# A change to a kernel

A Trainium2 kernel in raw Bass. Each change is traced through the code before it is run; then its result is given, and at the end why.

## The inputs

From the reference program:

~~~python
D_MODEL = 1024
BATCH = 1
SEQ = 2048
DEPTH = 1
DEC_BATCH = 8
DEC_SEQ = 16
PAST_LEN = 256
CHUNK = 64
LEFT_CHUNKS = 8
LEFT_CONTEXT = LEFT_CHUNKS * CHUNK
MIX_WIDTH = D_MODEL
HEAD_DIM = 64
ATT_WIDTH = MIX_WIDTH // 2
RWKV_WIDTH = MIX_WIDTH - ATT_WIDTH
ATT_HEADS = ATT_WIDTH // HEAD_DIM
RWKV_HEADS = RWKV_WIDTH // HEAD_DIM
MAX_REL_DIST = 128
DECAY_LORA = 64
ICLR_LORA = 64
RMS_EPS = 1e-6
GN_EPS = 64e-5
ATT_COLS = 4 * ATT_WIDTH
RWKV_SHIFT_COLS = 3 * RWKV_WIDTH + DECAY_LORA + ICLR_LORA
IN_COLS = ATT_COLS + RWKV_SHIFT_COLS + RWKV_WIDTH
kernel_name = 'hymba_chunkattn_rwkv7_stream_step'
F32 = jnp.float32
_drawn_inputs = setup_inputs
def setup_inputs(seed: int = 0) -> dict:
    key = jax.random.key(seed)
    ks = jax.random.split(key, 24)
    n = lambda i, shape: jax.random.normal(ks[i], shape, F32)
    win = min(LEFT_CONTEXT, PAST_LEN)
    return {
        'x_prompt': n(0, (BATCH, SEQ, D_MODEL)),
        'x_sample': n(1, (DEC_BATCH, DEC_SEQ, D_MODEL)),
        'cache_attn_k': n(2, (DEPTH, DEC_BATCH, ATT_HEADS, win, HEAD_DIM)),
        'cache_attn_v': n(3, (DEPTH, DEC_BATCH, ATT_HEADS, win, HEAD_DIM)),
        'state_rwkv_wkv': 0.1 * n(4, (DEPTH, DEC_BATCH, RWKV_HEADS, HEAD_DIM, HEAD_DIM)),
        'state_rwkv_shift': n(5, (DEPTH, DEC_BATCH, 1, RWKV_SHIFT_COLS)),
        'norm_gain': 1.0 + 0.05 * n(6, (DEPTH, D_MODEL)),
        'w_in': n(7, (DEPTH, D_MODEL, IN_COLS)) * D_MODEL ** -0.5,
        'q_norm_gain': 1.0 + 0.05 * n(8, (DEPTH, HEAD_DIM)),
        'k_norm_gain': 1.0 + 0.05 * n(9, (DEPTH, HEAD_DIM)),
        'rel_pos_bias': 0.1 * n(10, (DEPTH, ATT_HEADS, 2 * MAX_REL_DIST + 1)),
        'shift_mix': jax.random.uniform(ks[11], (DEPTH, RWKV_SHIFT_COLS), F32),
        'decay_base': jax.random.uniform(ks[12], (DEPTH, RWKV_WIDTH), F32, -6.0, -1.0),
        'decay_lora_up': 0.1 * n(13, (DEPTH, DECAY_LORA, RWKV_WIDTH)),
        'iclr_base': 0.1 * n(14, (DEPTH, RWKV_WIDTH)),
        'iclr_lora_up': n(15, (DEPTH, ICLR_LORA, RWKV_WIDTH)) * ICLR_LORA ** -0.5,
        'key_remove_scale': 0.85 + 0.05 * n(16, (DEPTH, RWKV_WIDTH)),
        'key_iclr_scale': 1.0 + 0.05 * n(17, (DEPTH, RWKV_WIDTH)),
        'bonus_scale': 0.1 * n(18, (DEPTH, RWKV_HEADS, HEAD_DIM)),
        'out_norm_gain': 1.0 + 0.05 * n(19, (DEPTH, RWKV_WIDTH)),
        'out_norm_bias': 0.01 * n(20, (DEPTH, RWKV_WIDTH)),
        'w_out': n(21, (DEPTH, MIX_WIDTH, D_MODEL)) * MIX_WIDTH ** -0.5,
    }
def setup_inputs(seed=0):
    import zlib
    import numpy as np
    out = dict(_drawn_inputs(seed))
    spreads = {}
    factors = {'q_norm_gain': 8.0, 'rel_pos_bias': 8.0, 'out_norm_gain': 3.085, 'out_norm_bias': 23.124}
    for name, (base, spread) in spreads.items():
        noise = np.random.default_rng([zlib.crc32(name.encode()), seed]).standard_normal(out[name].shape)
        drawn = base * np.exp(spread * noise) if base else spread * noise
        out[name] = __import__('jax').numpy.asarray(drawn.astype(out[name].dtype))
    for name, factor in factors.items():
        out[name] = (out[name] * factor).astype(out[name].dtype)
    return out
~~~

## The kernel

This version passes the check below. Parts that the changes do not touch are left out, as marked.

~~~python
import math
from contextlib import ExitStack
import concourse.bass as bass
from concourse import mybir
F32 = mybir.dt.float32
F32R = mybir.dt.float32r
ACT = mybir.ActivationFunctionType
ALU = mybir.AluOpType
AX_X = mybir.AxisListType.X
P = 128
D = 1024
KT = D // P
HD = 64
H = 8
PAIRS = H // 2
AW = H * HD
TILES = 16
DEC = TILES
NS, SL = 8, 16
# ... lines 20 to 25 left out
CH = 64
# ... lines 27 to 29 left out
SHIFT_COLS = 3 * AW + 128
ACT_TABLES = "natural_log_exp_and_others"
def wait(eng, sem, value):
    if isinstance(value, int) and value <= 0:
        return
    eng.wait_ge(sem, value)
# ... lines 36 to 53 left out
AT_SPARE = AT_W + 4 * D - AW - P
SHIFT_W0, GT = 4, 4
SIZES = (4, 4, 3, 3, 3)
XS_BLOCKS, V_BLOCKS = (0, 1, 2, 3, 4, 5, 6, 7, 12), (8, 9, 10, 11)
XS_TILES = len(XS_BLOCKS)
def shift_units():
# ... lines 60 to 75 stand in the diff
        self.base = (nc.sbuf_base + 31) // 32 * 32
        ctx.enter_context(nc.sbuf_tensor("slab", [P, SHARED_W], F32))
        def sem(name):
            return ctx.enter_context(nc.semaphore("n_" + name))
        self.shift_w_hi, self.shift_w_lo, self.shift_x_hi, self.shift_x_lo = (sem("shift_" + n) for n in ("w_hi", "w_lo", "x_hi", "x_lo"))
        self.shift_w_loaded, self.shift_x_loaded = [sem(f"shift_w_loaded{i}") for i in range(2)], sem("shift_x_loaded")
        self.xs_loaded, self.params_loaded = [sem(f"xs_loaded{i}") for i in range(2)], sem("params_loaded")
        self.gate_w_loaded, self.gate_x_loaded = [[sem(f"{n}{i}") for i in range(2)] for n in ("gate_w_loaded", "gate_x_loaded")]
        self.gate_w_hi, self.gate_w_lo = sem("gate_w_hi"), sem("gate_w_lo")
        self.gate_x_hi, self.gate_x_lo = sem("gate_x_hi"), sem("gate_x_lo")
        self.out_w_loaded, self.out_w_hi, self.out_w_lo = [sem(f"out_w_loaded{i}") for i in range(4)], sem("out_w_hi"), sem("out_w_lo")
        self.g_loaded, self.o_loaded = [[sem(f"{n}{i}") for i in range(2)] for n in ("g_loaded", "o_loaded")]
# ... lines 88 to 93 stand in the diff
        self.shift_x = self.place("shift_x", [P, 4, KT, P], AT_XT)
        self.shift_w_first = [self.place("shift_w_" + n, [P, SHIFT_W0, KT, P], AT_W + i * SHIFT_W0 * D, F32R) for i, n in enumerate(("hi", "lo"))]
        self.shift_x_first = [self.place("shift_x_" + n, [P, KT, GT, P], AT_X + (2 * i + 1) * GT * D, F32R) for i, n in enumerate(("hi", "lo"))]
        self.xs = [self.place(f"xs{i}", [P, XS_TILES, P], w) for i, w in enumerate((AT_XS0, AT_XS1))]
        self.consts, self.params = self.place("consts", [P, CONST_W], AT_CONSTS), self.place("params", [P, PARAMS_W], AT_PARAMS)
        self.gate_w = [self.place("gate_w_" + n, [P, 2, KT, AW], AT_X + i * KT * D, F32R) for i, n in enumerate(("hi", "lo"))]
        self.gate_x = [self.place("gate_x_" + n, [P, KT, P], AT_GATE_X + i * D, F32R) for i, n in enumerate(("hi", "lo"))]
        self.out_w = [self.place("out_w_" + n, [P, KT, D], AT_X + i * KT * D, F32R) for i, n in enumerate(("hi", "lo"))]
        self.z_gate, self.z_att, self.z = ([self.place(f"{n}{i}", [P, 2, AW], AT_TEMP + (2 * m + i) * D) for i in range(2)]
                                           for m, n in enumerate(("z_gate", "z_att", "z")))
# ... lines 104 to 108 left out
def attention_phase(nc, io, shared):
    with ExitStack() as ctx:
        def sb(name, shape, dt=F32):
            return ctx.enter_context(nc.sbuf_tensor("a_" + name, shape, dt))
        held = []
        def sem(name):
            held.append(ctx.enter_context(nc.semaphore("a_" + name)))
            return held[-1]
        def bank(name, n=1):
            return ctx.enter_context(nc.psum_tensor("a_ps_" + name, [P, n * 512], F32))
        QKV = 3 * AW
# ... lines 120 to 122 left out
        def at(name, shape, word, dt=F32):
            return shared.place("a_" + name, shape, word, dt)
        w_hi, w_lo = (at(n, [P, KT, QKV], AT_X + i * KT * QKV, F32R) for i, n in enumerate(("w_hi", "w_lo")))
        x_tok = at("x", [P, D], AT_XT)
        xT = [at(f"xT{i}", [P, KT, P], word) for i, word in enumerate((AT_RAW, AT_RAW + D, AT_XT + D))]
        x_hi, x_lo = ([sb(f"x_{n}0", [P, KT, P], F32R), at(f"x_{n}1", [P, KT, P], AT_XT + (2 + i) * D, F32R)]
                      for i, n in enumerate(("hi", "lo")))
        stage = at("stage", [P, 3 * QKV], AT_TEMP)
# ... lines 131 to 136 left out
        qk, qk_sq_out = at("qk", [P, 2, AW], AT_TEMP + 3 * QKV), at("qk_sq", [P, AW], AT_TEMP + 3 * QKV + 2 * AW)
# ... lines 138 to 159 left out
        w_hi_ready, w_lo_ready = sem("w_hi_ready"), sem("w_lo_ready")
# ... lines 161 to 163 left out
        x_hi_ready, x_lo_ready = sem("x_hi_ready"), sem("x_lo_ready")
# ... lines 165 to 173 left out
        k_stored, v_stored, new_stored = shared.k_stored, shared.v_stored, shared.new_stored
# ... lines 175 to 184 left out
        def _(sp):
# ... lines 186 to 198 left out
            def load_w(k):
                wait(sp, w_lo_ready, k - RAWS + 1)
# ... lines 201 to 204 left out
            def store_kv(t):
                rows = slice((t - 12) * P, (t - 11) * P)
# ... lines 207 to 210 left out
                sp.dma_start(io["v_prompt_new"][0, 0, :, rows, :].rearrange("h s d -> s h d"),
                             v[:, t % RING, :].rearrange("p (h d) -> p h d", h=H)).then_inc(v_stored, 16)
# ... lines 213 to 215 left out
            def load_for_projection():
                sp.wait_ge(xT_stored, 16 * (TILES + 1))
                sp.dma_start(shared.raw[0][:].rearrange("p k n -> p (k n)"), io["w_shift"][0]).then_inc(shared.shift_w_loaded[0], 16)
                sp.wait_ge(x_sumsq, DEC + 1)
                sp.wait_ge(proj_ready, 3 * TILES)
# ... lines 221 to 272 left out
        def _(pool):
# ... lines 274 to 278 left out
            def split_lo(n):
                pool.wait_ge(x_hi_ready, n + 1)
                wait(pool, proj_ready, 3 * (n - 1))
                nc.gpsimd.tensor_tensor(x_lo[n % 2][:], xT[n % 3][:], x_hi[n % 2][:].bitcast(F32), ALU.subtract).then_inc(x_lo_ready, 1)
            def norm_x(n):
                pool.wait_ge(row_loaded, 16 * (n + 1))
                pool.wait_ge(x_lo_ready, n + 1)
# ... lines 286 to 297 left out
            pool.wait_ge(x_lo_ready, 1)
# ... lines 299 to 302 left out
            nc.gpsimd.tensor_tensor(old_bias[:, :, FAR:OLD], old_bias[:, :, FAR:OLD], far, ALU.subtract).then_inc(bias_less, 1)
            nc.gpsimd.tensor_tensor(new_bias[:], new_bias[:], far, ALU.subtract).then_inc(bias_less, 1)
# ... lines 305 to 460 left out
        def _(dve):
# ... lines 462 to 503 left out
            def split_shift_w():
                dve.wait_ge(shared.shift_w_hi, 1)
                nc.vector.tensor_tensor(shared.shift_w_first[1][:, 0], shared.raw[0][:], shared.shift_w_first[0][:, 0].bitcast(F32),
                                        ALU.subtract).then_inc(shared.shift_w_lo, 1)
            def split_shift_x(k):
                dve.wait_ge(shared.shift_x_hi, k + 1)
                nc.vector.tensor_tensor(shared.shift_x_first[1][:, k], shared.shift_x[:, :, k, :], shared.shift_x_first[0][:, k].bitcast(F32),
                                        ALU.subtract).then_inc(shared.shift_x_lo, 1)
# ... lines 512 to 540 left out
        def _(pe):
            def first_projection():
                pe.wait_ge(x_hi_ready, 1)
                pe.wait_ge(x_lo_ready, 1)
                for k in range(KT):
                    pe.wait_ge(w_lo_ready, k + 1)
# ... lines 547 to 552 left out
            def projection(n):
                for g in range(3):
                    for k in range(KT):
                        for i, (a, w) in enumerate(((x_hi, w_hi), (x_hi, w_lo), (x_lo, w_hi))):
                            if k == 0 and i == 0:
                                if g == 0:
                                    pe.wait_ge(x_hi_ready, n + 1)
                                    pe.wait_ge(x_lo_ready, n + 1)
# ... lines 561 to 596 left out
            def turn_probs(t, c):
# ... lines 598 to 604 left out
                pe.wait_ge(new_biased, min(s + 2, NP * TILES))
# ... lines 606 to 621 left out
            def turn_o(t):
                pe.wait_ge(oT_ready, t + 1)
                pe.wait_ge(qkT_ready, min(2 * (t + 2), 2 * DEC) + 2)
                wait(pe, out_ready, t if t == TILES - 1 else 0)
# ... lines 626 to 687 left out
PARAMS += [("lora", AW), ("out_norm", 2 * AW // 2)]
PARAM_AT, PARAMS_W = {}, 0
# ... lines 690 to 692 left out
CONST_AT, CONST_W = {}, 0
# ... lines 694 to 696 left out
SHIFT_TILES = SHIFT_COLS // P
def rwkv_projection_phase(nc, io, shared):
    with ExitStack() as ctx:
        def sb(name, shape, dt=F32):
            return ctx.enter_context(nc.sbuf_tensor("j_" + name, shape, dt))
        held = []
        def sem(name):
            held.append(ctx.enter_context(nc.semaphore("j_" + name)))
            return held[-1]
        def at(name, shape, word, dt=F32):
            return shared.place("j_" + name, shape, word, dt)
        W_PARTS = ((0, SHIFT_W0, AT_W), (4, 7, AT_TEMP), (7, SHIFT_TILES, None))
        def weights(n, i):
            parts, tensors = [], []
            for a, b, word in W_PARTS:
                size, name = (b - a) * D, f"w_{n}{a}_"
                t = shared.shift_w_first[i] if a == 0 else sb(name, [P, b - a, KT, P], F32R) if word is None else at(name, [P, b - a, KT, P], word + i * size, F32R)
                parts += [t[:, c] for c in range(b - a)]
                tensors.append(t)
            first = V_BLOCKS[0] - W_PARTS[2][0]
            return parts, tensors[2][:, first:first + len(V_BLOCKS)]
        w_hi, v_w_hi = weights("hi", 0)
# ... lines 719 to 724 stand in the diff
        xs_first, r_consts, r_params = shared.xs, shared.consts, shared.params
        part = [sb(f"part{i}", [P, 1 + GT * P]) for i in range(2)]
        shift_in, rest = sb("shift_in", [P, SHIFT_TILES, 1 + NS]), sb("rest", [P, SHIFT_TILES])
        last_cols = sb("last_cols", [P, SHIFT_TILES, 2 + NS])
        ps = [ctx.enter_context(nc.psum_tensor(f"j_ps{i}", [P, GT * P], F32)) for i in range(2)]
        w_loaded, x_loaded = shared.shift_w_loaded, shared.shift_x_loaded
        w_hi_ready, w_lo_ready = shared.shift_w_hi, shared.shift_w_lo
        mix_loaded, rest_ready, last_zero = sem("mix_loaded"), sem("rest_ready"), sem("last_zero")
        x_hi_ready, x_lo_ready = shared.shift_x_hi, shared.shift_x_lo
# ... lines 734 to 740 stand in the diff
        def tiles_of(g):
            return SIZES[g]
        def first(g):
# ... lines 744 to 769 stand in the diff
            eng.wait_ge(shared.k_stored, 16 * 4)
            eng.wait_ge(shared.v_stored, 16 * 4)
            eng.wait_ge(shared.new_stored, 16 * 4)
        @block.sync
        def _(sp):
            def load_w(b):
                sp.dma_start(w_raw[b % 2][:].rearrange("p k n -> p (k n)"), io["w_shift"][W_ORDER[b]]).then_inc(w_loaded[b % 2], 16)
            def load_x(g):
                n = tiles_of(g)
# ... lines 779 to 781 left out
                wait(sp, shared.gate_w_lo, i)
                sp.dma_start(w_raw[0][:].rearrange("p k n -> p (k n)"), io["w_gate"][i]).then_inc(shared.gate_w_loaded[i % 2], 16)
            def load_xs(t):
                sp.dma_start(xs_first[t][:], io["xs_T"][:, :, t * P:(t + 1) * P].rearrange("c p n -> p c n")).then_inc(shared.xs_loaded[t], 16)
            def v_rows(t, shift):
# ... lines 787 to 814 stand in the diff
                    sp.wait_ge(x_lo_ready, KT)
# ... lines 816 to 822 stand in the diff
                    if g == GROUPS and c == 1:
                        sp.wait_ge(projected[j], i + 1)
# ... lines 825 to 836 stand in the diff
                    if g == GROUPS and c in (2, 3, 5):
                        load_gate_w({2: 2, 3: 3, 5: 4}[c])
                if g == 0:
                    sp.wait_ge(w_lo_ready, SHIFT_TILES)
                if g < GROUPS:
                    sp.wait_ge(x_lo_ready, KT * (g + 2))
                    if g + 2 <= GROUPS:
                        load_x(g + 2)
                    if g == 1:
                        load_gate_w(0)
                        sp.dma_start(w_raw[1][:], io["xT"][0]).then_inc(shared.gate_x_loaded[0], 16)
                    if g == GROUPS - 1:
# ... lines 849 to 857 stand in the diff
            sp.dma_start(io["shift_v_new"][1:1 + NS, :], io["v_raw_sample"][:, SL, :]).then_inc(last_stored, 16)
        @block.gpsimd
        def _(pool):
            nc.gpsimd.memset(last_cols[:], 0.0).then_inc(last_zero, 1)
            nc.gpsimd.memset(v_prev[0:1, :], 0.0).then_inc(v_zero, 1)
            pool.wait_ge(mix_loaded, 16)
            nc.gpsimd.tensor_scalar(rest[:], shift_in[:, :, 0], -1.0, 1.0, ALU.mult, ALU.add).then_inc(rest_ready, 1)
            pool.wait_ge(mix_loaded, 32)
# ... lines 866 to 880 stand in the diff
                act.wait_ge(w_loaded[b % 2], 16 * (b // 2 + 1))
                nc.scalar.activation(w_hi[W_ORDER[b]], w_raw[b % 2][:], ACT.Copy).then_inc(w_hi_ready, 1)
            def split_x(g, k):
                if k == 0:
                    act.wait_ge(x_loaded, 16 * (g + 1))
                    if g > 1:
                        for j in range(2):
                            act.wait_ge(projected[j], done(g - 2, j))
                n = tiles_of(g)
                nc.scalar.activation(x_hi[g % 2][:, k, 0:n, :], xT[:, 0:n, k, :], ACT.Copy).then_inc(x_hi_ready, 1)
            def store(q):
                g, c, a = SHIFT_UNITS[q]
                n = tiles_of(g)
                if c is not None:
                    act.wait_ge(mixed[q % 2], mixes(q) + 1)
                    act.dma_start(io["xs_T"][c, :, first(g) * P:(first(g) + n) * P], out[q % 2][:, 0:n * P]).then_inc(stored[q % 2], 16)
            def split_gate_w(i):
                if i == 0:
                    for j in range(2):
                        act.wait_ge(projected[j], done(GROUPS - 1, j))
                act.wait_ge(shared.gate_w_loaded[i % 2], 16 * (i // 2 + 1))
                nc.scalar.activation(gate_hi[:, 0, 2 * i:2 * i + 2, :], w_raw[0][:].rearrange("p k n -> p (k n)").rearrange("p (k n) -> p k n", k=2),
                                     ACT.Copy).then_inc(shared.gate_w_hi, 1)
            def split_gate_x():
                act.wait_ge(shared.gate_x_loaded[0], 16)
                nc.scalar.activation(gate_x_hi[:], w_raw[1][:], ACT.Copy).then_inc(shared.gate_x_hi, 1)
            for k in range(4, KT):
                split_x(0, k)
# ... lines 909 to 912 left out
            act.wait_ge(last_zero, 1)
            for g in range(GROUPS + 1):
                for q, m, c, a, j, i in units(g):
                    if g == 0 and m < len(AHEAD):
# ... lines 917 to 932 stand in the diff
                        if g == GROUPS:
                            now, before = by_stream(ps[j][:, n:], SL), by_stream(part[j][:, 1 + n:], SL + 1)
                            nc.scalar.activation(before[:, :, 0], shift_in[:, b, 1:], ACT.Copy, scale=share)
                            nc.scalar.activation(before[:, :, 1:], now, ACT.Copy, scale=share)
                            last = nc.scalar.activation(last_cols[:, b, 2:], now[:, :, SL - 1], ACT.Copy)
# ... lines 938 to 947 stand in the diff
        @block.vector
        def _(dve):
            def split_w(b):
                dve.wait_ge(w_hi_ready, b + 1)
                nc.vector.tensor_tensor(w_lo[W_ORDER[b]], w_raw[b % 2][:], w_hi[W_ORDER[b]].bitcast(F32), ALU.subtract).then_inc(w_lo_ready, 1)
            def split_x(g, k):
                n, hi = tiles_of(g), x_hi[g % 2]
                dve.wait_ge(x_hi_ready, KT * g + k + 1)
                nc.vector.tensor_tensor(x_lo[g % 2][:, k, 0:n, :], xT[:, 0:n, k, :], hi[:, k, 0:n, :].bitcast(F32),
                                        ALU.subtract).then_inc(x_lo_ready, 1)
            def split_gate_w(i):
                dve.wait_ge(shared.gate_w_hi, i + 1)
                nc.vector.tensor_tensor(gate_lo[:, 0, 2 * i:2 * i + 2, :], w_raw[0][:].rearrange("p k n -> p (k n)").rearrange("p (k n) -> p k n", k=2),
                                        gate_hi[:, 0, 2 * i:2 * i + 2, :].bitcast(F32), ALU.subtract).then_inc(shared.gate_w_lo, 1)
            def split_gate_x():
                dve.wait_ge(shared.gate_x_hi, 1)
                nc.vector.tensor_tensor(gate_x_lo[:], w_raw[1][:], gate_x_hi[:].bitcast(F32), ALU.subtract).then_inc(shared.gate_x_lo, 1)
            for k in range(4, KT):
                split_x(0, k)
            split_w(1)
            kept(dve)
            dve.wait_ge(rest_ready, 1)
            for g in range(GROUPS + 1):
                for q, m, c, a, j, i in units(g):
                    if g == 0 and m < len(AHEAD):
# ... lines 973 to 979 stand in the diff
                                                              in1=part[j][:, 0:n], op0=ALU.mult, op1=ALU.add)
                        if g == GROUPS:
# ... lines 982 to 991 stand in the diff
        def _(pe):
            for g in range(GROUPS + 1):
                n = tiles_of(g)
# ... lines 995 to 1005 stand in the diff
                        for e in range(3):
                            if c is not None:
                                b = XS_BLOCKS[c]
                                w, x = ((w_hi, x_hi), (w_lo, x_hi), (w_hi, x_lo))[e]
                                mm = nc.tensor.matmul(ps[j][:, 0:n * P], w[b][:, k, :], x[g % 2][:, k, 0:n, :].rearrange("p a n -> p (a n)"),
                                                      start=(k == 0 and e == 0), stop=(k == KT - 1 and e == 2))
                            else:
                                x, w = ((x_hi, v_w_hi), (x_hi, v_w_lo), (x_lo, v_w_hi))[e]
                                mm = nc.tensor.matmul(ps[j][:].rearrange("p (c n) -> p c n", c=len(V_BLOCKS)), x[g % 2][:, k, a, :], w[:, :, k, :],
                                                      start=(k == 0 and e == 0), stop=(k == KT - 1 and e == 2))
                    mm.then_inc(projected[j], 1)
def merged(*runs):
    at = [next(r, None) for r in runs]
    while any(a is not None for a in at):
        i = min((a, i) for i, a in enumerate(at) if a is not None)[1]
        at[i] = next(runs[i], None)
def rwkv_phase(nc, io, shared):
    with ExitStack() as ctx:
        def sb(name, shape, dt=F32):
            return ctx.enter_context(nc.sbuf_tensor("r_" + name, shape, dt))
        held = []
        def sem(name):
            held.append(ctx.enter_context(nc.semaphore("r_" + name)))
            return held[-1]
# ... lines 1030 to 1040 left out
        NB = NS // NCH
        def at(name, shape, word, dt=F32):
# ... lines 1043 to 1046 left out
        th = at("tanh", [HD, P], AT_SPARE + AW)
        TEMPS = ("sig", "acc", "inv_g", "a_gate", "kk", "kk_n", "fac", "kmod", "bmul", "rk", "bt", "kt", "w_mat")
        sig, acc, inv_g, a_gate, kk, kk_n, fac, kmod, bmul, rk, bt, kt, w_temp = (at(n, [P, PW], AT_TEMP + i * PW) for i, n in enumerate(TEMPS))
# ... lines 1050 to 1053 left out
        def second(i, part=0, parts=1):
# ... lines 1055 to 1083 left out
        def bank(name):
            return ctx.enter_context(nc.psum_tensor("r_ps_" + name, [P, 512], F32))
# ... lines 1086 to 1088 left out
        def const(name, mode=None):
            at, n = CONST_AT[name if mode is None else f"{name}_{mode}"]
            return consts[:, at:at + n]
        ident = const("ident")
        def param(name):
            at, n = PARAM_AT[name]
# ... lines 1095 to 1119 left out
        params_loaded, xs_loaded, states_loaded = shared.params_loaded, shared.xs_loaded, sem("states_loaded")
        r_loaded, v_loaded = sems2("r_loaded"), sems2("v_loaded")
        gate_w_loaded, gate_x_loaded, gate_written, gate_copied = shared.gate_w_loaded, shared.gate_x_loaded, sem("gate_written"), sem("gate_copied")
        gate_stored, w_hi_ready, w_lo_ready, x_hi_ready, x_lo_ready = sems2("gate_stored"), shared.gate_w_hi, shared.gate_w_lo, shared.gate_x_hi, shared.gate_x_lo
# ... lines 1124 to 1140 left out
        stored, dec_copied = shared.wkv_stored, sem("dec_copied")
# ... lines 1142 to 1145 left out
        LEVEL_AT, CHAIN_AT = 4.1, (20.5, 26.85)
# ... lines 1147 to 1168 left out
        def written(eng, t, name):
            eng.wait_ge(job_written[name], t + 1)
            return ps_job[place(name)[0]], job_read[name]
        def was_written(eng, t, name):
            wait(eng, job_written[name], t)
        def was_read(eng, t, name):
            eng.wait_ge(job_read[name], t + 1)
        def need(eng, t, *names):
            for n in names:
                eng.wait_ge(ready[n], t + 1)
        def past(eng, t, *names):
            for n in names:
                wait(eng, ready[n], t)
# ... lines 1182 to 1197 left out
        AHEAD = 1
# ... lines 1199 to 1202 left out
        def tiles(eng, front, back, mix=nothing, tail=nothing, gates=nothing, first_gates=nothing, out=nothing):
# ... lines 1204 to 1226 left out
        def arrived(eng, t, u):
            eng.wait_ge(xs_loaded[u], 8 * t + 16 - 8 * u)
        def v_arrived(eng, t, u):
            eng.wait_ge(v_loaded[u], 48 * (t // 2 + 1))
        def r_arrived(eng, t, u):
            wait(eng, r_loaded[u], 8 * t - 8 * u)
# ... lines 1233 to 1235 left out
        def _(sp):
            def load_xs(t, u, part, loaded):
                sp.dma_start(xs[u][:, part, :], io["xs_T"][part, :, t * P:(t + 1) * P].rearrange("c p n -> p c n")).then_inc(loaded[u], 16)
# ... lines 1239 to 1245 left out
            sp.wait_ge(x_lo_ready, 1)
            load_gate_w(last_w - 2)
            sp.wait_ge(w_lo_ready, last_w - 2)
            load_gate_w(last_w - 1)
            sp.wait_ge(w_lo_ready, last_w - 1)
            load_gate_w(last_w)
            sp.wait_ge(w_lo_ready, last_w + 1)
            load_gate_x(1)
            sp.dma_start(states[:], io["state_in"]).then_inc(states_loaded, 16)
            def store_gates(t, j):
                sp.wait_ge(gate_copied, 2 * t + 1 + j)
                sp.dma_start(io["gates"][t * P:(t + 1) * P, j * AW:(j + 1) * AW], gate_out[j][:]).then_inc(gate_stored[j], 16)
# ... lines 1258 to 1264 left out
            def load_go(n, gate_loaded, att_loaded):
                rows, b = slice(n * P, (n + 1) * P), n % 2
                sp.dma_start(z_gate[b][:].rearrange("p g n -> p (g n)"), io["gates"][rows, :]).then_inc(gate_loaded, 16)
                sp.dma_start(z_att[b][:, 0, :], io["o_att"][rows, :]).then_inc(att_loaded, 16)
                sp.dma_start(z_att[b][:, 1, :], io["o_rwkv"][rows, :]).then_inc(att_loaded, 16)
# ... lines 1270 to 1282 left out
            def gates(t, u, mode):
                if t == DEC:
                    yield 0.5
                    sp.wait_ge(x_lo_ready, DEC + 1)
                    load_out_w(0)
                    load_out_w(1)
                for j in range(2):
# ... lines 1290 to 1294 left out
                    if j == 0 and t < DEC:
                        sp.wait_ge(x_lo_ready, t)
# ... lines 1297 to 1324 left out
                yield 20
                past(sp, t - 1, "rhat")
                load_xs(t, u, slice(0, 4), r_loaded)
            def front(t, u, mode):
# ... lines 1329 to 1334 stand in the diff
            def tail(t, u, mode):
                yield 17.5 if mode == "p" else 45.5 - LAST_TAIL
                need(sp, t, "out")
                for n in range(NCH):
                    rows = io["o_rwkv"][t * P + n * CH:t * P + (n + 1) * CH, :].rearrange("l (c g d) -> g l c d", g=2, d=HD)
                    for g in range(2):
                        sp.dma_start(rows[g], y_tok[half(g), cols_of(n)].rearrange("p (c d) -> p c d", c=PAIRS)).then_inc(o_stored, 16)
            def back(t, u, mode):
                if mode == "s":
                    yield 20
                    sp.wait_ge(state_ready, NCH * TILES)
                    sp.dma_start(io["wkv_prompt_new"], state[:]).then_inc(stored, 16)
                    for n in range(NCH):
# ... lines 1348 to 1350 left out
                        sp.dma_start(io["wkv_sample_new"][:, :, now, :].rearrange("p c b d -> p c (b d)"),
                                     states[:, :, now, :].rearrange("p c b d -> p c (b d)")).then_inc(stored, 16)
            tiles(sp, front, back, mix, tail, gates, first_gates, out)
            for j in range(2):
                sp.wait_ge(gate_stored[j], 16 * (TILES + 1))
            sp.wait_ge(o_stored, 64 * TILES)
        @block.gpsimd
        def _(pool):
# ... lines 1359 to 1362 left out
            pool.wait_ge(params_loaded, 32)
            nc.gpsimd.tensor_scalar(kiclr_rest[:], param("key_iclr_scale"), -1.0, 1.0, ALU.mult, ALU.add).then_inc(set_up, 1)
# ... lines 1365 to 1370 left out
            def front(t, u, mode):
# ... lines 1372 to 1389 left out
                nc.gpsimd.tensor_tensor(bm[u][:, :, 0, :], bm[u][:, :, 0, :], repeated(const("eye"), UNITS), ALU.add).then_inc(ready["a_eye"], 1)
            def back(t, u, mode):
                if mode == "s":
# ... lines 1393 to 1395 left out
                    for n in range(NCH):
# ... lines 1397 to 1401 left out
                        if n == 1:
# ... lines 1403 to 1408 left out
                            nc.gpsimd.tensor_tensor(halves, halves, base, ALU.add).then_inc(ready["y_based"], 1)
# ... lines 1410 to 1412 left out
            def tail(t, u, mode):
# ... lines 1414 to 1432 left out
                nc.gpsimd.tensor_tensor(halves, halves, base, ALU.add).then_inc(ready["y_based"], 1)
                yield 14.1
                need(pool, t, "y_based", "v_bonus")
                nc.gpsimd.tensor_tensor(y_tok[:], y_tok[:], y_sq[:], ALU.add).then_inc(ready["out"], 1)
            def split_x(t):
                pool.wait_ge(x_hi_ready, t + 1)
                nc.gpsimd.tensor_tensor(x_lo[:], x_raw[t % 2][:], x_hi[:].bitcast(F32), ALU.subtract).then_inc(x_lo_ready, 1)
# ... lines 1440 to 1443 left out
            def out(t, u, mode):
                yield 0.9
                for k in range(2):
                    pool.wait_ge(shared.out_w_hi, k + 1)
                    nc.gpsimd.tensor_tensor(out_lo[:, k, :], out_raw[k][:].rearrange("p k n -> p (k n)"), out_hi[:, k, :].bitcast(F32),
                                            ALU.subtract).then_inc(shared.out_w_lo, 1)
            tiles(pool, front, back, mix, tail, gates, out=out)
        @block.scalar
        def _(act):
            act.wait_ge(set_up, 5)
            def mix(t, u, mode):
# ... lines 1455 to 1461 left out
                ps, read = written(act, t, "decay")
# ... lines 1463 to 1467 left out
                ps, read = written(act, t, "iclr")
# ... lines 1469 to 1475 left out
            def front(t, u, mode):
# ... lines 1477 to 1497 left out
                for name, buf in (("k_tok", k_swap), ("b_tok", b_tok)):
                    if name == "k_tok":
                        yield 14
                        ps, read = written(act, t, "bonus")
                        nc.scalar.activation(bonus[u][:], ps[:, 0:2 * UNITS].rearrange("p (m o) -> p m o", o=2)[:, :, 0], ACT.Copy).then_inc(read, 1)
                    yield {"k_tok": 22.9, "b_tok": 24.1}[name]
                    ps, read = written(act, t, name)
                    nc.scalar.activation(buf[u][:].rearrange("p m d -> p (m d)"), ps[:], ACT.Copy).then_inc(read, 1)
            def back(t, u, mode):
                for l in range(LEVELS[mode] - 1):
# ... lines 1508 to 1510 left out
                    nc.scalar.activation(y_mat[u][:].rearrange("p m n -> p (m n)"), ps_q[:], ACT.Copy).then_inc(y_ready, 1)
                for n in range(NCH):
                    yield CHAIN_AT[n] + 0.7
                    act.wait_ge(rhs_written, 2 * t + n + 1)
                    nc.scalar.activation(rhs[:, units_of(n)].rearrange("p m d -> p (m d)"), ps_rhs[:, cols_of(n)], ACT.Copy).then_inc(rhs_ready, 1)
# ... lines 1516 to 1518 left out
                    nc.scalar.activation(u_tok[:, units_of(n)].rearrange("p m d -> p (m d)"), ps_w[:, cols_of(n)], ACT.Copy).then_inc(u_ready, 1)
# ... lines 1520 to 1529 left out
            def split_x(t):
                act.wait_ge(gate_x_loaded[t % 2], 16 * (t // 2 + 1))
                wait(act, gate_written, 2 * t)
                nc.scalar.activation(x_hi[:], x_raw[t % 2][:], ACT.Copy).then_inc(x_hi_ready, 1)
            def copy_gates(t, j):
# ... lines 1535 to 1538 left out
                nc.scalar.activation(gate_out[j][:], ps_gate[:], ACT.Copy).then_inc(gate_copied, 1)
# ... lines 1540 to 1603 left out
        def _(dve):
            dve.wait_ge(set_up, 5)
            def mix(t, u, mode):
# ... lines 1607 to 1618 left out
                ps, read = written(dve, t, "kk_sum")
# ... lines 1620 to 1631 left out
            def front(t, u, mode):
# ... lines 1633 to 1660 left out
                for name, out, n in (("B0", bm, 0), ("K0", km, 0), ("B1", bm, 1), ("K1", km, 1)):
                    yield GRAM_AT[n] + 1.2
                    ps, read = written(dve, t, name)
# ... lines 1664 to 1812 left out
        def _(pe):
            all_units = [(n, c) for n in range(NCH) for c in range(PAIRS)]
            def turn_two(t, name, src, name_swap, src_swap):
                ps, done = free_bank(t, name)
# ... lines 1817 to 1826 left out
            def mix(t, u, mode):
# ... lines 1828 to 1841 left out
                ps, done = free_bank(t, "kk_sum")
                nc.tensor.matmul(ps[:], const("head_ones"), kk_sq[:], start=True, stop=True).then_inc(done, 1)
            def front(t, u, mode):
                yield 11.5
                need(pe, t, "rkr")
                ps, done = free_bank(t, "bonus")
# ... lines 1848 to 1869 left out
            def back(t, u, mode):
# ... lines 1871 to 1942 left out
                def to_streams(n):
# ... lines 1944 to 1950 left out
                    for tok, of, swap in ((k_swap, v_of, True), (b_tok, u_of, False)):
                        for c in range(PAIRS):
                            ps, at = (ps_s, ps_q)[c // 2], slice((c % 2) * NB * HD, (c % 2 + 1) * NB * HD)
# ... lines 1954 to 1963 left out
                for n in range(NCH):
                    at = CHAIN_AT[n]
# ... lines 1966 to 2069 left out
def output_phase(nc, io, shared):
    with ExitStack() as ctx:
        def sb(name, shape, dt=F32):
            return ctx.enter_context(nc.sbuf_tensor("o_" + name, shape, dt))
        def sem(name):
            return ctx.enter_context(nc.semaphore("o_" + name))
        DK = PAST // P
        DW = PAST + P
# ... lines 2078 to 2081 left out
        def at(name, shape, word, dt=F32):
# ... lines 2083 to 2099 left out
        ps_s = ctx.enter_context(nc.psum_tensor("o_ps_s", [P, 512], F32))
        ps_o = ctx.enter_context(nc.psum_tensor("o_ps_o", [P, 512], F32))
        ident_zero, ident_ready = sem("ident_zero"), sem("ident_ready")
        w_lo_ready, g_loaded, o_loaded, gate_ready, z_ready = shared.out_w_lo, shared.g_loaded, shared.o_loaded, shared.silu_ready, shared.z_ready
# ... lines 2104 to 2120 left out
        def _(sp):
            def load_go(n):
                wait(sp, z_ready, n - 1)
                rows = slice((n + TILE0) * P, (n + TILE0 + 1) * P)
# ... lines 2125 to 2143 left out
            def store_o(b):
                sp.wait_ge(o_ready, b + 1)
                rows = io["o_att"][DEC * P + b * SL:DEC * P + (b + 1) * SL, :]
# ... lines 2147 to 2220 left out
        def _(dve):
# ... lines 2222 to 2230 left out
            def add(t, j):
# ... lines 2232 to 2243 left out
            def bias_and_max(b):
# ... lines 2245 to 2248 left out
                at = DW - SL - b * SL
# ... lines 2250 to 2359 left out
        shared = Shared(nc, ctx)
# ... lines 2361 to 2364 left out
def laid_out(inputs):
# ... lines 2366 to 2370 left out
    def blocks(w, width):
# ... lines 2372 to 2392 left out
    rows = [inputs["norm_gain"][0].reshape(KT, P).T]
    rows += [np.tile(inputs[n][0], 2)[:, None] for n in ("q_norm_gain", "k_norm_gain")]
# ... lines 2395 to 2418 left out
    arrays, io = {}, {}
# ... lines 2420 to 2422 left out
        io[name] = nc.dram_tensor(f"in_{name}", a.shape, F32, kind="ExternalInput").ap()
    for name, a in laid_out({n: _np.asarray(a) for n, a in inputs.items()}).items():
        arrays[f"in_{name}"] = a
        io[name] = nc.dram_tensor(f"in_{name}", a.shape, F32, kind="ExternalInput").ap()
    for name, shape in _OUTS:
        io[name] = nc.dram_tensor(f"out_{name}", shape, F32, kind="ExternalOutput").ap()
    for name, shape in _SCRATCH:
        io[name] = nc.dram_tensor(f"scratch_{name}", shape, F32, kind="Internal").ap()
# ... lines 2431 to 2433 left out
~~~

## The check

Each version is built for the chip and then run in the instruction-level simulator with its race detector on. The run must end, and the outputs must be finite and agree with the reference within bounds. A version can fail by a data race, a semaphore race, a deadlock, NaN or inf, wrong values, a read of memory that it has not written, or a refusal by the build. The simulator fills memory that was never written with NaN and refuses most reads of bytes that still belong to an earlier tile.

## Change 1, to the kernel above

~~~diff
--- before.py
+++ after.py
@@ -60,16 +60,15 @@
     units = []
     for g, n in enumerate(SIZES):
         blocks, values = [(g, c, None) for c in range(XS_TILES)], [(g, None, a) for a in range(n)]
-        if g == 0:
-            units += blocks + values
-        else:
-            for i in range(n):
-                units += [blocks[i], values[i]]
-            units += blocks[n:]
+        at = 5 if g == 0 else 0
+        units += blocks[:at]
+        for i in range(n):
+            units += [blocks[at + i], values[i]]
+        units += blocks[at + n:]
     return units
 SHIFT_UNITS = shift_units()
 def shift_stores(j, before):
-    return sum((1 if a is None else 4) for q, (g, c, a) in enumerate(SHIFT_UNITS[:before]) if q % 2 == j)
+    return sum(q % 2 == j for q, (g, c, a) in enumerate(SHIFT_UNITS[:before]) if c is not None)
 class Shared:
     def __init__(self, nc, ctx):
         self.nc = nc
@@ -88,6 +87,7 @@
         self.z_first_hi, self.z_first_lo = sem("z_first_hi"), sem("z_first_lo")
         self.silu_ready, self.z_ready = sem("silu_ready"), sem("z_ready")
         self.k_stored, self.v_stored, self.new_stored, self.att_stored = (sem(n + "_stored") for n in ("k", "v", "new", "att"))
+        self.v_stored_by_token = sem("v_stored_by_token")
         self.xs_stored, self.shift_stored = [sem(f"xs_stored{i}") for i in range(2)], sem("shift_stored")
         self.o_stored, self.wkv_stored, self.y_stored = sem("o_stored"), sem("wkv_stored"), [sem(f"y_stored{i}") for i in range(2)]
         self.raw = [self.place(f"raw{i}", [P, KT, P], AT_RAW + i * D) for i in range(2)]
@@ -719,6 +719,7 @@
         out = [sb(f"out{i}", [P, GT * P]) for i in range(2)]
         w_lo, v_w_lo = weights("lo", 1)
         v_prev, v_share = at("v_prev", [P, AW], AT_TEMP + 6 * D), sb("v_share", [P, AW])
+        v_raw = [shared.shift_x[:, 3, 4 * i:4 * i + 4, :].rearrange("p k n -> p (k n)") for i in range(2)]
         w_raw, xT = shared.raw, shared.shift_x
         x_hi, x_lo = ([shared.shift_x_first[m], at(f"x_{n}1", [P, KT, GT, P], AT_X + 2 * m * GT * D, F32R)] for m, n in enumerate(("hi", "lo")))
         (gate_hi, gate_lo), (gate_x_hi, gate_x_lo) = shared.gate_w, shared.gate_x
@@ -734,7 +735,7 @@
         projected, parted, mixed = ([sem(f"{n}{i}") for i in range(2)] for n in ("projected", "parted", "mixed"))
         stored, last_stored = shared.xs_stored, shared.shift_stored
         v_zero, v_set_up, v_raw_stored, v_prev_loaded = sem("v_zero"), sem("v_set_up"), sem("v_raw_stored"), sem("v_prev_loaded")
-        v_less, v_shared, v_mixed = sem("v_less"), sem("v_shared"), sem("v_mixed")
+        v_copied, v_less, v_shared, v_mixed, v_stored = sem("v_copied"), sem("v_less"), sem("v_shared"), sem("v_mixed"), shared.v_stored_by_token
         GROUPS = len(SIZES) - 1
         ctx.callback(clear_semaphores, nc, held)
         block = ctx.enter_context(nc.Block())
@@ -744,26 +745,25 @@
             return sum(SIZES[:g])
         def prompt_cols(g):
             return (SIZES[g] - (g == GROUPS)) * P
-        W_ORDER = XS_BLOCKS + V_BLOCKS
-        AHEAD = [[m + 2] for m in range(5)] + [[7, 8], [9, 10], [11, 12]]
+        W_ORDER = XS_BLOCKS[:6] + V_BLOCKS + XS_BLOCKS[6:]
+        AHEAD = [[2], [3], [4, 5], [6, 7], [8, 9], [10], [11], [12]]
         first_unit = [next(q for q, unit in enumerate(SHIFT_UNITS) if unit[0] == g) for g in range(len(SIZES))] + [len(SHIFT_UNITS)]
         def units(g):
             for q in range(first_unit[g], first_unit[g + 1]):
                 yield q, q - first_unit[g], SHIFT_UNITS[q][1], SHIFT_UNITS[q][2], q % 2, q // 2
         def done(g, j):
             return (first_unit[g + 1] + 1 - j) // 2
+        GATE_AT = (0, 4, 7, 9)
+        def splits(g, m):
+            if g == 0:
+                return {2: (0,), 3: (1,), 4: (2,), 5: (3,), 6: (4, 5), 7: (6, 7)}.get(m, ())
+            return (m - 3,) if 0 <= m - 3 < KT else ()
         def tile_of(g, a):
             return first(g) + a
         def mixes(q):
             return sum(unit[1] is not None and i % 2 == q % 2 for i, unit in enumerate(SHIFT_UNITS[:q]))
         def values(q):
             return sum(unit[2] is not None for unit in SHIFT_UNITS[:q])
-        def part_free(eng, q):
-            if q > 1:
-                if SHIFT_UNITS[q - 2][1] is None:
-                    eng.wait_ge(v_mixed, values(q - 2) + 1)
-                else:
-                    eng.wait_ge(mixed[q % 2], mixes(q - 2) + 1)
         def by_stream(ap, size):
             return ap[:, 0:NS * size].rearrange("p (b l) -> p b l", b=NS)
         def kept(eng):
@@ -787,28 +787,28 @@
                 if t == DEC:
                     return io["v_raw_sample"][:, 1 - shift:1 - shift + SL, :]
                 return io["v_raw"][t * P + 1 - shift:(t + 1) * P + 1 - shift, :]
-            def turn_rows(t, j, i):
-                sp.wait_ge(parted[j], i + 1)
-                sp.dma_start(v_rows(t, 0), part[j][:, 0:AW]).then_inc(v_raw_stored, 16)
+            def turn_rows(t):
+                sp.wait_ge(v_copied, t + 1)
+                sp.dma_start(v_rows(t, 0), v_raw[t % 2]).then_inc(v_raw_stored, 16)
                 wait(sp, v_mixed, t)
                 sp.wait_ge(v_set_up, 32)
                 sp.wait_ge(v_raw_stored, 16 * (t + 1))
                 sp.dma_start(v_prev[:], v_rows(t, 1)).then_inc(v_prev_loaded, 16)
-            def store_v(t, j):
+            def store_v(t):
                 sp.wait_ge(v_mixed, t + 1)
                 for n in range(2):
                     tokens = slice(n * CH, (n + 1) * CH)
-                    rows = out[j][tokens, 0:AW].rearrange("l (c g d) -> l c g d", g=2, d=HD)
+                    rows = v_raw[t % 2][tokens].rearrange("l (c g d) -> l c g d", g=2, d=HD)
                     for g in range(2):
                         sp.dma_start(io["v_tok"][t, g * CH:(g + 1) * CH, n * PAIRS * HD:(n + 1) * PAIRS * HD].rearrange("l (c d) -> l c d", d=HD),
-                                     rows[:, :, g, :]).then_inc(stored[j], 16)
+                                     rows[:, :, g, :]).then_inc(v_stored, 16)
             sp.dma_start(shift_in[:], io["shift_in"]).then_inc(mix_loaded, 16)
             sp.wait_ge(v_zero, 1)
             sp.dma_start(io["v_raw"][0:1, :], v_prev[0:1, :]).then_inc(v_set_up, 16)
             sp.dma_start(io["v_raw_sample"][:, 0, :], io["shift_v"][1:1 + NS, :]).then_inc(v_set_up, 16)
             for b in range(2, SHIFT_TILES):
                 sp.wait_ge(w_lo_ready, b - 1)
-                if b == 7:
+                if b == 6:
                     sp.wait_ge(shared.att_stored, 16 * TILES)
                 load_w(b)
                 if b == 3:
@@ -816,7 +816,6 @@
                     load_x(1)
             sp.dma_start(v_share[:], io["shift_v"][0:1, :].broadcast_to([P, AW])).then_inc(mix_loaded, 16)
             for g in range(GROUPS + 1):
-                last = None
                 for q, m, c, a, j, i in units(g):
                     if g == GROUPS and c == 0:
                         load_gate_w(1)
@@ -825,12 +824,11 @@
                         load_xs(1)
                     if a is not None:
                         t = tile_of(g, a)
-                        turn_rows(t, j, i)
-                        if last is not None:
-                            store_v(t - 1, last)
-                        last = j
-                        if a == tiles_of(g) - 1:
-                            store_v(t, j)
+                        turn_rows(t)
+                        store_v(t)
+                        if t == DEC:
+                            sp.wait_ge(v_stored, 64 * (DEC + 1))
+                            sp.dma_start(r_consts[:], io["shape_consts"]).then_inc(shared.params_loaded, 16)
                     if g == GROUPS and c == 4:
                         sp.wait_ge(projected[j], i + 1)
                         sp.dma_start(r_params[:], io["params"]).then_inc(shared.params_loaded, 16)
@@ -849,9 +847,8 @@
                         for j in range(2):
                             sp.wait_ge(stored[j], 16 * shift_stores(j, first_unit[1]))
                         load_xs(0)
-                        sp.dma_start(r_consts[:], io["shape_consts"]).then_inc(shared.params_loaded, 16)
             for j in range(2):
-                sp.wait_ge(parted[j], done(GROUPS, j))
+                sp.wait_ge(parted[j], mixes(len(SHIFT_UNITS) + j))
             sp.dma_start(io["shift_new"], last_cols[:]).then_inc(last_stored, 16)
             sp.wait_ge(v_raw_stored, 16 * (DEC + 1))
             sp.dma_start(io["shift_v_new"][0:1, :], io["v_raw"][TILES * P:TILES * P + 1, :]).then_inc(last_stored, 16)
@@ -866,15 +863,15 @@
             for q, (g, c, a) in enumerate(SHIFT_UNITS):
                 if a is None:
                     continue
-                t, j = tile_of(g, a), q % 2
+                t = tile_of(g, a)
                 pool.wait_ge(v_prev_loaded, 16 * (t + 1))
-                pool.wait_ge(parted[j], q // 2 + 1)
-                nc.gpsimd.tensor_tensor(v_prev[:], v_prev[:], part[j][:, 0:AW], ALU.subtract).then_inc(v_less, 1)
+                pool.wait_ge(v_copied, t + 1)
+                nc.gpsimd.tensor_tensor(v_prev[:], v_prev[:], v_raw[t % 2], ALU.subtract).then_inc(v_less, 1)
                 pool.wait_ge(v_less, t + 1)
                 nc.gpsimd.tensor_tensor(v_prev[:], v_prev[:], v_share[:], ALU.mult).then_inc(v_shared, 1)
                 pool.wait_ge(v_shared, t + 1)
-                wait(pool, stored[j], 16 * shift_stores(j, q))
-                nc.gpsimd.tensor_tensor(out[j][:, 0:AW], v_prev[:], part[j][:, 0:AW], ALU.add).then_inc(v_mixed, 1)
+                pool.wait_ge(v_raw_stored, 16 * (t + 1))
+                nc.gpsimd.tensor_tensor(v_raw[t % 2], v_prev[:], v_raw[t % 2], ALU.add).then_inc(v_mixed, 1)
         @block.scalar
         def _(act):
             def split_w(b):
@@ -917,16 +914,20 @@
                         for b in AHEAD[m]:
                             split_w(b)
                     act.wait_ge(projected[j], i + 1)
-                    part_free(act, q)
                     if a is not None:
-                        nc.scalar.activation(part[j][:, 0:AW], ps[j][:], ACT.Copy).then_inc(parted[j], 1)
+                        t = tile_of(g, a)
+                        if g == 0:
+                            act.wait_ge(x_lo_ready, KT + 4 * (t % 2) + 4)
+                        wait(act, v_stored, 64 * (t - 1))
+                        nc.scalar.activation(v_raw[t % 2], ps[j][:], ACT.Copy).then_inc(v_copied, 1)
                     else:
+                        wait(act, mixed[j], mixes(q))
                         b = XS_BLOCKS[c]
                         share = shift_in[:, b, 0:1]
                         n = prompt_cols(g)
                         if g > 0:
                             before = SHIFT_UNITS.index((g - 1, c, None))
-                            act.wait_ge(parted[before % 2], before // 2 + 1)
+                            act.wait_ge(parted[before % 2], mixes(before) + 1)
                         nc.scalar.activation(part[j][:, 0:1], last_cols[:, b, (g + 1) % 2:(g + 1) % 2 + 1], ACT.Copy, scale=share)
                         nc.scalar.activation(part[j][:, 1:1 + n], ps[j][:, 0:n], ACT.Copy, scale=share)
                         last = nc.scalar.activation(last_cols[:, b, g % 2:g % 2 + 1], ps[j][:, n - 1:n], ACT.Copy)
@@ -938,10 +939,11 @@
                         last.then_inc(parted[j], 1)
                     if q > 0:
                         store(q - 1)
-                    if g < GROUPS and 0 <= m - 3 < KT:
-                        split_x(g + 1, m - 3)
-                    if g == GROUPS and m in (0, 4, 6, 8):
-                        split_gate_w(max(m - 2, 0) // 2)
+                    if g < GROUPS:
+                        for k in splits(g, m):
+                            split_x(g + 1, k)
+                    if g == GROUPS and m in GATE_AT:
+                        split_gate_w(GATE_AT.index(m))
                     if g == GROUPS and m == 2:
                         split_gate_x()
             store(len(SHIFT_UNITS) - 1)
@@ -973,7 +975,7 @@
                         for b in AHEAD[m]:
                             split_w(b)
                     if c is not None:
-                        dve.wait_ge(parted[j], i + 1)
+                        dve.wait_ge(parted[j], mixes(q) + 1)
                         wait(dve, stored[j], 16 * shift_stores(j, q))
                         b, n = XS_BLOCKS[c], prompt_cols(g)
                         last = nc.vector.scalar_tensor_tensor(out=out[j][:, 0:n], in0=ps[j][:, 0:n], scalar=rest[:, b:b + 1],
@@ -982,10 +984,11 @@
                             last = nc.vector.scalar_tensor_tensor(out=by_stream(out[j][:, n:], SL), in0=by_stream(ps[j][:, n:], SL), scalar=rest[:, b:b + 1],
                                                                   in1=by_stream(part[j][:, 1 + n:], SL + 1)[:, :, 0:SL], op0=ALU.mult, op1=ALU.add)
                         last.then_inc(mixed[j], 1)
-                    if g < GROUPS and 0 <= m - 3 < KT:
-                        split_x(g + 1, m - 3)
-                    if g == GROUPS and m in (0, 4, 6, 8):
-                        split_gate_w(max(m - 2, 0) // 2)
+                    if g < GROUPS:
+                        for k in splits(g, m):
+                            split_x(g + 1, k)
+                    if g == GROUPS and m in GATE_AT:
+                        split_gate_w(GATE_AT.index(m))
                     if g == GROUPS and m == 2:
                         split_gate_x()
         @block.tensor
@@ -995,11 +998,11 @@
                 for q, m, c, a, j, i in units(g):
                     if q > 1:
                         if SHIFT_UNITS[q - 2][1] is None:
-                            pe.wait_ge(parted[j], i)
+                            pe.wait_ge(v_copied, values(q - 2) + 1)
                         else:
                             pe.wait_ge(mixed[j], mixes(q - 2) + 1)
                     if g == 0:
-                        pe.wait_ge(w_lo_ready, m + 1 if c is not None else SHIFT_TILES)
+                        pe.wait_ge(w_lo_ready, 1 + W_ORDER.index(XS_BLOCKS[c] if c is not None else V_BLOCKS[-1]))
                     for k in range(KT):
                         if m == 0:
                             pe.wait_ge(x_lo_ready, KT * g + k + 1)
@@ -1329,6 +1332,7 @@
                 yield 12
                 wait(sp, ready["ps_y"], t - 1)
                 wait(sp, ready["v_bonus"], t - 1)
+                sp.wait_ge(shared.v_stored_by_token, 64 * (TILES + 1))
                 sp.dma_start(v_tok[u][:].rearrange("p m d -> p (m d)"), io["v_tok"][t]).then_inc(v_loaded[u], 16)
                 for g in range(2):
                     sp.dma_start(v_swap[u][half(g)].rearrange("p m d -> p (m d)"), io["v_tok"][t, half(1 - g), :]).then_inc(v_loaded[u], 16)
~~~

### Trace

1. The hunks, in order.
- `shift_units`: group 0 becomes five blocks, then four block/value pairs. `shift_stores` counts only block units.
- `Shared`: new semaphore `v_stored_by_token`.
- `v_raw[i]`: two views of `shared.shift_x[:, 3, 4i:4i+4, :]`, 512 words each.
- New `v_copied`; `v_stored` names the shared semaphore.
- `W_ORDER`, `AHEAD`, `GATE_AT` and `splits` change; `part_free` goes.
- sync: `turn_rows` and `store_v` use `v_raw`. The `att_stored` wait moves to b == 6. The `r_consts` load moves after the last value store. The closing `parted` wait is recounted.
- gpsimd: mixes in place in `v_raw`.
- scalar: values are copied to `v_raw`; waits are recounted.
- vector: `parted` count and split schedule.
- tensor: `ps` reuse wait and weight count.
- `rwkv_phase`: waits `64 * (TILES + 1)` before loading `v_tok`.

2. Unit order. Group 0 is b0..b4, b5, v0, b6, v1, b7, v2, b8, v3: 13 units. Group 1 has 13, and groups 2 to 4 have 12 each. The total is 62. Are any blocks lost? `blocks[at + n:]` is `blocks[9:]`, empty, for group 0 and b4..b8 for group 1. None are lost.

3. Weights. `W_ORDER` is 0..5, 8, 9, 10, 11, 6, 7, 12. At m=5 PE waits for `w_lo_ready` 6, at m=6 (v0) for 10, at m=7 (block 6) for 11, at m=9 (block 7) for 12 and at m=11 (block 12) for 13. `AHEAD` has split b=9 by m=4, b=10 at m=5, 11 at m=6 and 12 at m=7, each before that unit's own wait. No cycle forms. The first block at or above 7 is now b=6 (block 8), the first in the `sb` part; `load_w(6)` follows the `att_stored` wait, and scalar's `w_hi` write waits for that load. The move matches.

4. Is `v_raw` free when it is first written? Slot 3 is read only for groups of four tiles, 0 and 1, since `xT[:, 0:n, k, :]` has n=3 later. For t=0 scalar waits for `x_lo_ready` 8+0+4 = 12, so group 1's k=0..3 are subtracted; for t=1 it waits for 16. Vector waits for `x_hi_ready` before each subtraction, so both readers are finished. Could this hang? `splits(0, m)` handles k=3 at m=5, before v0 at m=6, and k=4..7 at m=6 and 7, before v1 at m=8. Vector finishes k=3 without v0's result, and k=4..7 without v1's. It closes.

5. `ps` and `part` reuse. After a value unit PE waits for `v_copied` `values(q - 2) + 1`; after a block, for `mixed[j]`. Scalar waits for `mixed[j]` `mixes(q)`, all prior block mixes on that parity, before writing `part[j]`. `parted` now increments only for blocks, and each reader uses `mixes(...) + 1`. The closing wait `mixes(62 + j)` keeps parity j and counts all of them. `out[j]` is protected by `stored[j]` at the complete prior total, so its wait admits only one set of increments.

6. The in-place mix. Scalar's copy raises `v_copied`; sync stores the raw rows, and gpsimd overwrites `v_raw` only after `v_raw_stored` 16(t+1). Sync issues raw store t+1 only after `v_copied` t+2 and `v_mixed` t+1. Gpsimd reached `v_mixed` t+1 by waiting on that raw total, so the total cannot be filled by the next store. `v_prev` is reloaded only after `v_mixed` t. All operands are SBUF, legal for gpsimd.

7. Group 4 gates. Scalar splits gate weights 0..3 at m=0, 4, 7, 9. Sync loads 1 at c=0, 2 at c=2 (m=4), 3 at c=3 (m=6) and 4 at c=5. Load 3 waits for `gate_w_lo` 3, from vector's m=7, which needs load 2 only. The last value is at m=5; its `v_stored` wait needs earlier stores plus its own four. No cycle. Where the constants overlay other tensors is set by offsets in left-out lines.

8. Reuse of the two `v_raw` halves. Scalar runs `wait(act, v_stored, 64 * (t - 1))` before the copy. `store_v(t)` issues four DMAs, each `.then_inc(v_stored, 16)`, so 64 per tile. For t=0 and 1 nothing is awaited. For t=2 the value is 64, meant to say that tile 0's stores have finished reading `v_raw[0]`. Can tile 1's stores supply part of that 64?

9. Sync issues `store_v(0)` after `v_mixed` 1. Then `turn_rows(1)` waits for `v_copied` 2, `v_mixed` 1, `v_set_up` and `v_raw_stored` 32; `store_v(1)` waits for `v_mixed` 2. None is a wait on `v_stored`. Scalar supplies `v_copied` 2 at m=8, before its t=2 wait at m=10. Gpsimd's second mix needs `v_prev_loaded` 32 and `v_raw_stored` 32, other DMAs' semaphores. So eight stores can be outstanding on one semaphore when scalar waits for 64. Three completed stores of tile 0 plus one of tile 1 also give 64.

10. Does sharing the sync queue close it? The Trainium skill's DMA page states that completion is not FIFO per issuing engine, and that two DMAs in flight sharing one semaphore can meet a wait early through the later one's increments. It does not close. The middle trip t=8 waits for 448 while tile 7's stores may run; the last, t=16, waits for 960 while tile 15's stores may run, with 1024 possible. The full waits `64 * (DEC + 1)` and `64 * (TILES + 1)` are 1088, the total, and are sound.

11. Consequence in memory: a premature pass lets scalar write `v_raw[0]` while a tile 0 store still reads it. That data hazard exists only through the ambiguous wait. The other double-buffered streams printed here, where they wait on DMA completions, either count per parity or wait for the full prior total.

12. Weighing: unit order, weight counts, slot 3 reuse, PSUM reuse and the gate schedule close. The single defect is the partial wait on `v_stored`, open from the first reuse on. A detector that checks whether different increments can meet a wait should object there, ahead of the resulting buffer overlap. The forecast is a semaphore race, with a data race the alternative naming.

Verdict before the run: it fails with a semaphore race (chance of passing: 14 in 100).

### Result

The version passed the check. It also gave the right result on a Trainium2 chip.

## Why change 1 passed

A near version deadlocked:

~~~text
DeadlockException: Deadlock detected!
simulate(): machine quiescent with 7 timeline(s) still parked — deadlock:
  Core 0: ACT waits for DVE, DVE waits for ACT.
  Core 0: ACT is stuck at I-6709 (Activation, kernel.py:918): n_shift_x_lo (Sem103) is 14 and must be >= 16. DVE I-7205 (TensorTensor, kernel.py:953) would add 1, but DVE is stuck at it; 25 more instructions would add to it.
  Core 0: DVE is stuck at I-7205 (TensorTensor, kernel.py:953): n_shift_x_hi (Sem102) is 14 and must be >= 15. ACT I-6712 (Activation, kernel.py:883) would add 1, but comes 2 instructions after I-6709, where ACT is stuck; 25 more instructions would add to it.
[cut]
~~~

From that version to this one:

~~~diff
--- before.py
+++ after.py
@@ -754,5 +754,9 @@
         def done(g, j):
             return (first_unit[g + 1] + 1 - j) // 2
-        SPLIT_AT, GATE_AT = (2, 3, 3, 3), (0, 4, 7, 9)
+        GATE_AT = (0, 4, 7, 9)
+        def splits(g, m):
+            if g == 0:
+                return {2: (0,), 3: (1,), 4: (2,), 5: (3,), 6: (4, 5), 7: (6, 7)}.get(m, ())
+            return (m - 3,) if 0 <= m - 3 < KT else ()
         def tile_of(g, a):
             return first(g) + a
@@ -936,6 +940,7 @@
                     if q > 0:
                         store(q - 1)
-                    if g < GROUPS and 0 <= m - SPLIT_AT[g] < KT:
-                        split_x(g + 1, m - SPLIT_AT[g])
+                    if g < GROUPS:
+                        for k in splits(g, m):
+                            split_x(g + 1, k)
                     if g == GROUPS and m in GATE_AT:
                         split_gate_w(GATE_AT.index(m))
@@ -980,6 +985,7 @@
                                                                   in1=by_stream(part[j][:, 1 + n:], SL + 1)[:, :, 0:SL], op0=ALU.mult, op1=ALU.add)
                         last.then_inc(mixed[j], 1)
-                    if g < GROUPS and 0 <= m - SPLIT_AT[g] < KT:
-                        split_x(g + 1, m - SPLIT_AT[g])
+                    if g < GROUPS:
+                        for k in splits(g, m):
+                            split_x(g + 1, k)
                     if g == GROUPS and m in GATE_AT:
                         split_gate_w(GATE_AT.index(m))
~~~

The tightest spot is the pair of `v_raw` halves, which overlay `shift_x` slot 3. Scalar overwrites them only after `act.wait_ge(x_lo_ready, KT + 4 * (t % 2) + 4)`: 12 for tile 0, 16 for tile 1. `splits` must therefore finish group 1's k=7 before v1 at m=8; `6: (4, 5), 7: (6, 7)` does.

The near version did k = m - 2, so k=5 at m=7 left `n_shift_x_lo` at 14. ACT waited for 16 at m=8, ahead of its split k=6; DVE needed `n_shift_x_hi` 15 from that split. The message prints these numbers.

Reuse of a half by a later tile rests on `wait(act, v_stored, 64 * (t - 1))`. Before `store_v(t)`, `turn_rows(t)` runs `sp.wait_ge(v_raw_stored, 16 * (t + 1))`. Raw store t is issued on the same queue behind `store_v(t - 1)`. By the Trainium skill's DMA page, each engine's increment is strongly ordered after every earlier write of that engine. For t below 16 the raw store has 128 rows and the value stores 64, so by that page's rule all use 16 engines. Full completion thus means that the previous tile's increments have landed, and only the awaited stores can supply the 64. Likely this ordering is what the checker credits; no message says so.

The trace in hindsight. Step 9 went wrong: "So eight stores can be outstanding on one semaphore when scalar waits for 64." It dismissed `v_raw_stored` 32 as one of the "other DMAs' semaphores". Raw store 1 is issued after `store_v(0)`, and `sp.wait_ge(v_raw_stored, 16 * (t + 1))` precedes `store_v(1)`. The strongly ordered increment on each of the same 16 engines therefore carries tile 0's four increments with it.

Step 10 took the page's no-FIFO warning as final without checking engine counts. The page's example is a later k = 1 DMA after a k = 16 one, and these shapes do not give that. Steps 11 and 12 inherit the false overlap; the same argument clears t=8 (448) and t=16 (960). For t=16 the order needed is raw store 15 after `store_v(14)`, before `store_v(15)`. Raw store 16, whose leading dimension is 8, is not needed for it.

Step 4 found the place where the near version broke and traced its counts correctly.

To carry over. When several DMAs share one counting semaphore, check whether the issuer waits, before the next batch, for the full count of a DMA queued behind the previous batch, and whether that DMA and the batch's DMAs all use all 16 engines. When split work is re-timed against a buffer overlay, place each split and each wait by unit number on both engines.
